# A change to a kernel

A Trainium2 kernel in raw Bass. Each change is traced through the code before it is run; then its result is given, and at the end why.

## The inputs

From the reference program:

~~~python
D_MODEL = 1024
BATCH = 1
SEQ = 1024
DEPTH = 1
DEC_BATCH = 1
DEC_SEQ = 64
PAST_LEN = 512
CHUNK = 64
D_MIX = D_MODEL
D_SSM = D_MIX // 2
D_CONV = D_MIX - D_SSM
SSM_GROUP = 16
N_SSM_GROUPS = D_SSM // SSM_GROUP
SSM_STATE = 64
CONV_WIDTH = 3
CONV_HEADS = 8
D_PROJ = D_SSM + 3 * D_CONV
N_EXPERTS = 64
TOP_K = 6
N_EXPERT_GROUPS = 8
TOPK_GROUPS = 4
D_EXPERT = 256
D_SHARED = D_EXPERT
ROUTED_SCALE = 2.5
MOE_BLOCK = 128
DEEPNORM_ALPHA = (2.0 * DEPTH) ** 0.25
DEEPNORM_BETA = (8.0 * DEPTH) ** -0.25
LN_EPS = 1e-5
RMS_EPS = 1e-6
kernel_name = 'hybrid_s5_shortconv_moe_stream'
~~~

The reference program's inputs, by name, type and shape:

~~~text
x_prompt: float32 [1, 1024, 1024]
x_sample: float32 [1, 64, 1024]
state_ssm_re: float32 [1, 1, 32, 64]
state_ssm_im: float32 [1, 1, 32, 64]
cache_conv: float32 [1, 1, 2, 512]
ln_in_g: float32 [1024]
ln_in_b: float32 [1024]
w_in: float32 [1, 1024, 2048]
lam_re: float32 [1, 32, 64]
lam_im: float32 [1, 32, 64]
log_dt: float32 [1, 32]
ssm_b_re: float32 [1, 32, 64, 16]
ssm_b_im: float32 [1, 32, 64, 16]
ssm_c_re: float32 [1, 32, 16, 64]
ssm_c_im: float32 [1, 32, 16, 64]
ssm_d: float32 [1, 512]
w_glu: float32 [1, 512, 512]
b_glu: float32 [1, 512]
conv_w: float32 [1, 3, 512]
beta_ssm: float32 [1, 512]
beta_conv: float32 [1, 512]
w_out: float32 [1, 1024, 1024]
ln1_g: float32 [1, 1024]
ln1_b: float32 [1, 1024]
w_router: float32 [1, 1024, 64]
router_bias: float32 [1, 64]
w_gate: float32 [1, 64, 1024, 256]
w_up: float32 [1, 64, 1024, 256]
w_down: float32 [1, 64, 256, 1024]
ws_gate: float32 [1, 1024, 256]
ws_up: float32 [1, 1024, 256]
ws_down: float32 [1, 256, 1024]
ln2_g: float32 [1, 1024]
ln2_b: float32 [1, 1024]
~~~

## The kernel

This version passes the check below. Parts that the changes do not touch are left out, as marked.

~~~python
from contextlib import ExitStack
import numpy as np
import concourse.bass as bass
from concourse import mybir
ALU = mybir.AluOpType
ACT = mybir.ActivationFunctionType
F32 = mybir.dt.float32
F32R = mybir.dt.float32r
I32 = mybir.dt.int32
BF16 = mybir.dt.bfloat16
P = 128
D = 1024
KD = D // P
# ... lines 14 to 16 left out
N_TILES = (N_TOK + P - 1) // P
# ... lines 18 to 21 left out
GROUPS = 32
GC = 16
STATE = 64
GT = P // GC
T = 8
NK = N_TOK // T
NKP = N_PROMPT // T
N_EXP = 64
N_EGRP = 8
TOP_GROUPS = 4
TOP_K = 6
# ... lines 33 to 36 left out
DN_SLOTS = 2
# ... lines 38 to 44 left out
ALPHA = 2.0 ** 0.25
# ... lines 46 to 57 left out
    def link(ins, sem=own):
        count[sem] = count.get(sem, 0) + 1
        ins.then_inc(sem, 1)
        eng.wait_ge(sem, count[sem])
# ... lines 62 to 70 left out
    def sb(self, name, shape, dt=F32, side=None):
        return self.ctx.enter_context(self.nc.sbuf_tensor(f"{self.stage}_{name}", shape, dt, side=side))
    def ps(self, name, shape, dt=F32):
        return self.ctx.enter_context(self.nc.psum_tensor(f"{self.stage}_{name}", shape, dt))
    def sem(self, name):
        self.sems.append(self.nc.alloc_semaphore(f"{self.stage}_{name}"))
        return self.sems[-1]
# ... lines 78 to 81 left out
def trunk_stage(nc, io, keep, co):
    with ExitStack() as ctx:
        m = Pools(nc, ctx, "trunk")
        x = m.sb("x", [P, N_TILES, D])
        lng, lnb = m.sb("lng", [P, D]), m.sb("lnb", [P, D])
# ... lines 87 to 95 left out
        par = m.sb("par", [P, 5, GROUPS])
# ... lines 97 to 148 left out
        def _(act):
# ... lines 150 to 166 left out
            def turned(i):
                for half in range(2):
# ... lines 169 to 171 left out
                    act.activation(keep.hT[:, 4 * half:4 * half + 4, i * P:i * P + w],
                                   pst[:, n % 4, :, 0:w], ACT.Copy).then_inc(s_ev, 1)
# ... lines 174 to 183 left out
            for k, dst in enumerate((co.cs, co.csw)):
                act.wait_ge(s_part, 2 + k)
                act.activation(dst[:, :], pso[:, 1 + k, :], ACT.Copy)
        @block.gpsimd
        def _(pool):
# ... lines 189 to 191 left out
            link(pool.affine_select(out=keep.ident[:, :], in_=ones_sq[:, :], compare_op=ALU.is_equal, fill=0.0,
                                    base=0, pattern=[[-1, P]], channel_multiplier=1))
# ... lines 194 to 197 left out
            link(pool.iota(fill_i[:, :], pattern=[[1, per_part]], base=ROWS, channel_multiplier=0))
# ... lines 199 to 210 left out
            link(pool.tensor_tensor(co.bbsw[:, :, :], tb_sw[:, 0], tb_sw[:, 1], ALU.subtract))
# ... lines 212 to 235 left out
        def _(v):
            link = chain(v, s_v)
            tt, ts, stt = v.tensor_tensor, v.tensor_scalar, v.scalar_tensor_tensor
            def cmul(outr, outi, ar, ai, br, bi, tmp):
# ... lines 240 to 243 left out
                tt(outr, tmp[0], tmp[1], ALU.subtract)
# ... lines 245 to 263 left out
            for k in range(2):
# ... lines 265 to 267 left out
                link(ts(n, n, ROUND, None, ALU.subtract))
# ... lines 269 to 330 left out
            link(tt(tmp[2], tmp[3], tmp[2], ALU.subtract))
# ... lines 332 to 352 left out
            link(tt(co.ah0[:, :], tmp[0], tmp[1], ALU.subtract))
# ... lines 354 to 356 left out
def mixing_stage(nc, io, keep, co):
    with ExitStack() as ctx:
        m = Pools(nc, ctx, "mix")
        RING = IN_RING
# ... lines 361 to 388 left out
        sb = m.ps("ssm", [P, 4, 512])
# ... lines 390 to 399 left out
        s_cvout, s_fin, s_finp, s_finc, s_out = m.sem("cvout"), m.sem("fin"), m.sem("finp"), m.sem("finc"), m.sem("out")
# ... lines 401 to 420 left out
        def _(sp):
# ... lines 422 to 468 left out
            for k, (re, im) in enumerate(((io.out_ssm_re_p, io.out_ssm_im_p), (io.out_ssm_re_s, io.out_ssm_im_s))):
                sp.dma_start(re[0, 0], fo[:, k, 0:STATE]).then_inc(s_out, 16)
                sp.dma_start(im[0, 0], fo[:, k, STATE:P]).then_inc(s_out, 16)
                n_out += 2
            sp.wait_ge(s_out, 16 * n_out)
# ... lines 474 to 476 left out
        def _(act):
            n = 0
            for kind, c in order:
                if kind in ("u", "v", "gb"):
                    for (lo, ln) in TOK_CHUNKS:
# ... lines 482 to 495 left out
                        act.activation(dst, src, ACT.Copy).then_inc(s_pact, 1)
                if kind == "T":
                    if c:
                        act.wait_ge(s_bu, 3 * c)
                    for h in range(2):
                        act.wait_ge(s_bpt, 2 * c + h + 1)
                        src = sb[:, h, :].rearrange("p (g q) -> p g q", g=4)
                        act.activation(bt[:, 4 * h:4 * h + 4, :], src, ACT.Copy).then_inc(s_bt, 1)
                        act.activation(btsw[:, 4 * h:4 * h + 4, 0:64], src[:, :, 64:128], ACT.Copy).then_inc(s_bt, 1)
                        act.activation(btsw[:, 4 * h:4 * h + 4, 64:128], src[:, :, 0:64], ACT.Copy).then_inc(s_bt, 1)
                if kind == "Y":
                    if c:
                        act.wait_ge(s_yout, 16 * T * c)
                    for j, (g0, gn) in enumerate(TRIPLES):
                        act.wait_ge(s_y, 3 * c + j + 1)
                        act.activation(y[:, g0:g0 + gn, :], sb[:, j, 0:gn * NK].rearrange("p (g k) -> p g k", g=gn),
                                       ACT.Copy).then_inc(s_yev, 1)
        @block.gpsimd
        def _(pool):
            link = chain(pool, s_g)
            def product(outr, outi, ar, ai, br, bi, t):
# ... lines 517 to 520 left out
                link(pool.tensor_tensor(outr, t[0], t[1], ALU.subtract))
# ... lines 522 to 547 left out
            link(pool.affine_select(out=swap[:, :], in_=swap[:, :], compare_op=ALU.not_equal, fill=-1.0,
                                    base=-64, pattern=[[-1, P]], channel_multiplier=1))
            link(pool.affine_select(out=swap[:, :], in_=swap[:, :], compare_op=ALU.not_equal, fill=1.0,
                                    base=64, pattern=[[-1, P]], channel_multiplier=1))
# ... lines 552 to 562 left out
            for c in range(KH):
# ... lines 564 to 570 left out
                for lvl in range(7):
# ... lines 572 to 576 left out
                    link(pool.tensor_tensor(cos[:, :, n:2 * n], a, b, ALU.subtract))
# ... lines 578 to 586 left out
        def _(pe):
            pn = 0
            for kind, c in order:
                if kind in column:
                    i = tiles.index((kind, c))
                    pe.wait_ge(s_w[i % RING], 16 * (i // RING + 1))
                    for lo, ln in TOK_CHUNKS:
                        if pn >= 3:
                            pe.wait_ge(*emptied[pn - 3])
                        for k in range(KD):
                            mm = pe.matmul(proj[:, pn % 3, 0:ln], win[:, i % RING, k, :], hT[:, k, lo:lo + ln],
                                           start=(k == 0), stop=(k == KD - 1))
                        mm.then_inc(s_proj, 1)
# ... lines 600 to 608 left out
                if kind == "S":
                    pe.wait_ge(s_c, c + 1)
                    for h in range(2):
                        for q in range(4):
                            gi = 4 * h + q
                            mm = pe.matmul(sb[0:GC, 2 + h, q * P:(q + 1) * P], co.bb[:, GT * c + gi, :],
                                           c1[:, gi, 0:T * GC], start=True, stop=True)
                    mm.then_inc(s_k, 1)
                    pe.wait_ge(s_bt, 6 * (c + 1))
                    pe.wait_ge(s_uin, 16 * T * (c + 1))
                    for j, (g0, gn) in enumerate(TRIPLES):
# ... lines 620 to 627 left out
                        for q in range(gn):
                            mm = pe.matmul(sb[:, b, q * NK:(q + 1) * NK], btsw[:, g0 + q, :], u[:, g0 + q, :],
                                           start=True, stop=True)
                        mm.then_inc(s_bu, 1)
                if kind == "Y":
                    pe.wait_ge(s_toep, 16 * T * (c + 1))
                    pe.wait_ge(s_rot, c + 1)
                    for j, (g0, gn) in enumerate(TRIPLES):
                        for q in range(gn):
# ... lines 637 to 639 left out
                            mm = pe.matmul(o, c2[:, gi, :], hs[:, gi, :], start=False, stop=True)
                        mm.then_inc(s_y, 1)
            pe.wait_ge(s_fin, KH)
            for k in range(2):
                pe.matmul(misc[0:GROUPS, k * P:(k + 1) * P], fin[:, k, 0, :], keep.ident[:, :], start=True, stop=False)
                mm = pe.matmul(misc[0:GROUPS, k * P:(k + 1) * P], fin[:, k, 1, :], swap[:, :], start=False, stop=True)
            mm.then_inc(s_finp, 1)
        @block.vector
        def _(v):
# ... lines 649 to 652 left out
            def coefficients(c):
# ... lines 654 to 662 left out
                link(tt(bp[:, :, :].rearrange("p g (s c) -> p g s c", c=GC), a, b, ALU.subtract), s_bp)
# ... lines 664 to 673 left out
                link(tt(c2[:, :, :].rearrange("p g (s c) -> p g s c", c=GC), a, b, ALU.subtract), s_c)
# ... lines 675 to 757 left out
def output_stage(nc, io, keep, rt):
    with ExitStack() as ctx:
# ... lines 760 to 762 left out
        w.dn_h, w.dn_l = m.sb("wd_h", [P, 2, D], F32R), m.sb("wd_l", [P, 2, D], F32R)
        w.eps = m.sb("eps", [P, 2])
        w.rr = m.sb("rr", [P, N_TILES, 2])
        with ExitStack() as early:
            a = Pools(nc, early, "out")
            w.out_h, w.out_l = (a.sb(n, [P, KD, D], F32R, "right") for n in ("wo_h", "wo_l"))
            gate_stage(nc, io, keep, w)
        rt.raw_up = rt.pool.sb("raw_up", [P, UP_SLOTS, 2, KD, D_EXP], F32, "right")
        rt.raw_dn = rt.pool.sb("raw_dn", [P, DN_SLOTS, 2, D], F32, "right")
        project_stage(nc, io, keep, w, rt)
def gate_stage(nc, io, keep, w):
    with ExitStack() as ctx:
# ... lines 775 to 783 left out
        raw = m.sb("raw", [P, 3, D])
# ... lines 785 to 802 left out
        def place(j):
            kind, k = PIECES[j]
            at = raw[:, j % 3, :]
            if kind == "out":
                return at, w.out_h[:, k, :], w.out_l[:, k, :]
            if kind == "dn":
                return at, w.dn_h[:, k, :], w.dn_l[:, k, :]
            pair = slice(2 * k, 2 * k + 2)
            return at.rearrange("p (k n) -> p k n", k=2), w.in_h[:, pair, :], w.in_l[:, pair, :]
# ... lines 812 to 814 left out
        def _(sp):
# ... lines 816 to 821 left out
            for j, (kind, k) in enumerate(PIECES):
# ... lines 823 to 827 left out
                at = place(j)[0]
# ... lines 829 to 835 left out
        def _(act):
# ... lines 837 to 850 left out
            def high(j):
                at, hi, _ = place(j)
                act.wait_ge(s_raw[j % 3], 16 * loads(j))
                scale = beta[:, j:j + 1] if PIECES[j][0] == "out" else 1.0
                act.activation(hi, at, ACT.Copy, scale=scale).then_inc(s_high, 1)
# ... lines 856 to 872 left out
        def _(pool):
# ... lines 874 to 886 left out
            for j in range(DVE_PIECES, len(PIECES)):
                at, hi, lo = place(j)
                pool.wait_ge(s_high, j + 1)
                pool.tensor_tensor(lo, at, hi.bitcast(F32), ALU.subtract).then_inc(s_low_pool, 1)
        @block.tensor
        def _(pe):
            def squares(part, tiles):
                for i in tiles:
                    mm = pe.matmul(pm[:, 2 * i + part:2 * i + part + 1], ssq[:, part, i * P:(i + 1) * P], ones[:, :],
                                   start=True, stop=True)
                return mm
# ... lines 898 to 900 left out
            for n, (ch, mo) in enumerate(glu):
# ... lines 902 to 904 left out
                for k in range(KH):
                    mm = pe.matmul(pl[:, n % 4, 0:ln], w_glu[:, k, mo * P:(mo + 1) * P],
                                   gn[:, k, lo:lo + ln], start=(k == 0), stop=(k == KH - 1))
                mm.then_inc(s_glu, 1)
# ... lines 909 to 917 left out
        def _(v):
# ... lines 919 to 930 left out
            def low(j):
                at, hi, lo = place(j)
                v.wait_ge(s_high, j + 1)
                if PIECES[j][0] == "out":
                    stt(out=lo, in0=at, scalar=beta[:, j:j + 1], in1=hi.bitcast(F32), op0=ALU.mult,
                        op1=ALU.subtract).then_inc(s_low_dve, 1)
                else:
                    tt(lo, at, hi.bitcast(F32), ALU.subtract).then_inc(s_low_dve, 1)
# ... lines 939 to 946 left out
                        low(j)
            add_square(len(glu) - 1)
            v.wait_ge(s_rt, 1)
            link(v.reciprocal(w.rr[:, :, :], w.rr[:, :, :]))
def project_stage(nc, io, keep, w, rt):
    with ExitStack() as ctx:
        m = Pools(nc, ctx, "proj")
        gT, ycT = keep.gT, keep.ycT
# ... lines 955 to 961 stand in the diff
        rs = m.sb("rs", [P, 2])
        hid_h, hid_l = m.sb("hid_h", [P, 2, P], F32R), m.sb("hid_l", [P, 2, P], F32R)
        NE, NG = N_EXP, N_EGRP
        sg, hid = res[:, 0:D_EXP], res[:, D_EXP:2 * D_EXP]
        lists = res[:, 512:512 + 2 * P].rearrange("p (s w) -> p s w", w=2)
        nblk, ends, cmp, one_e = (res[:, 768 + k * NE:768 + (k + 1) * NE] for k in range(4))
# ... lines 968 to 974 stand in the diff
        g8 = m.sb("g8", [P, NG, 8])
        gs, gl = m.sb("gs", [P, NG + TOP_GROUPS]), m.sb("gl", [P, NG + TOP_GROUPS])
        top_g, top_e, pen = m.sb("top_g", [P, 8]), m.sb("top_e", [P, 8]), m.sb("pen", [P, NG])
        wt, wsum = m.sb("wt", [P, N_TILES, NE]), m.sb("wsum", [P, 1])
        mask_b = m.sb("mask_b", [P, N_TILES, NE], BF16)
        upper, ones_b = m.sb("upper", [P, P], BF16), m.sb("ones_b", [P, P], BF16)
        first8, row = m.sb("first8", [P, 8]), m.sb("row", [P, TOP_K])
        pay = m.sb("pay", [P, N_TILES, TOP_K, 2])
        dst = m.sb("dst", [P, N_TILES, TOP_K], I32)
        eo, jo, over, before = (m.sb(n, [P, 1]) for n in ("eo", "jo", "over", "before"))
        whole, third, odd, both, in0, in1 = (m.sb(n, [P, 1]) for n in ("whole", "third", "odd", "both", "in0", "in1"))
        even_i, evens, trip = m.sb("even_i", [1, 64], I32), m.sb("evens", [1, 64]), m.sb("trip", [1, 1])
        at = m.sb("at", [P, 1], I32)
        po = m.ps("po", [P, 2, 2, 512])
        pt = m.ps("pt", [P, 2, 512])
# ... lines 990 to 997 stand in the diff
        s_up, s_silu, s_hid, s_ht, s_hh, s_hl, s_pd, s_out = (
            m.sem(n) for n in ("up", "silu", "hid", "ht", "hh", "hl", "pd", "out"))
        s_bias, s_const = m.sem("bias"), m.sem("const")
        s_mask, s_rank, s_key, s_dst, s_count, s_put = (
            m.sem(n) for n in ("mask", "rank", "key", "dst", "count", "put"))
# ... lines 1003 to 1025 stand in the diff
                for side, src in enumerate((io.w_gate, io.w_up)):
                    sp.dma_start(rt.raw_up[:, e, side, :, :],
                                 src[0, e].rearrange("(p k) n -> p k n", p=P)).then_inc(rt.up_in[e % 2], 16)
                if e < DN_SLOTS:
                    sp.dma_start(rt.raw_dn[:, e, :, :], io.w_down[0, e].rearrange("(p k) n -> p k n", p=P)).then_inc(
                        rt.down_in[e % 2], 16)
            sp.dma_start(res[:, :], io.resid[0:P, :]).then_inc(s_res, 16)
            sp.dma_start(lng[:, :], io.ln1_g[0].partition_broadcast(P)).then_inc(s_ln, 16)
            sp.dma_start(lnb[:, :], io.ln1_b[0].partition_broadcast(P)).then_inc(s_ln, 16)
            sp.dma_start(w_rt[:, :, :], io.w_router[0].rearrange("(k p) n -> p k n", p=P)).then_inc(s_wr, 16)
            sp.dma_start(bias, io.router_bias[0].partition_broadcast(P)).then_inc(s_bias, 16)
            for i in range(1, N_TILES):
                sp.wait_ge(s_z, 2 * i)
                sp.dma_start(res[:, :], io.resid[i * P:(i + 1) * P, :]).then_inc(s_res, 16)
                finished(i - 1)
# ... lines 1041 to 1056 stand in the diff
                if N_TILES + 2 > q >= 2:
                    act.wait_ge(s_po, 2 * (q - 1))
                elif q >= N_TILES + 2:
                    act.wait_ge(s_up, q - N_TILES - 1)
                if q >= N_TILES:
                    act.wait_ge(s_xt, 2 * (q - N_TILES + 1))
                n = rows_of(q)
                for part, src in enumerate((gT, ycT)):
                    act.activation(in_h[:, q % 2, KH * part:KH * (part + 1), 0:n], src[:, :, tile_of(q)],
                                   ACT.Copy).then_inc(s_inh, 1)
            def turned(i):
                for h, dst_t in enumerate((gT, ycT)):
                    act.wait_ge(s_tr, 2 * i + h + 1)
                    act.activation(dst_t[:, :, i * P:(i + 1) * P], pt[:, h, :].rearrange("p (k t) -> p k t", k=4),
                                   ACT.Copy).then_inc(s_xt, 1)
# ... lines 1072 to 1075 left out
                act.activation(x[:, i % 2, :], x[:, i % 2, :], ACT.Identity, bias=rs[:, 1:2],
                               scale=rs[:, 0:1]).then_inc(s_nm, 1)
            def gate(i):
                act.wait_ge(s_rl, i + 1)
                if i >= 2:
                    act.wait_ge(s_chosen, i - 1)
                act.activation(sc[:, i % 2, :], pm[:, 0:NE], ACT.Sigmoid).then_inc(s_lg, 1)
            def residual(i):
                act.wait_ge(s_res, 16 * (i + 1))
# ... lines 1085 to 1093 stand in the diff
                    act.wait_ge(s_hid, j)
                else:
                    act.wait_ge(s_z, 2 * N_TILES)
                act.activation(sg, po[:, 0, j % 2, 0:D_EXP], ACT.Silu).then_inc(s_silu, 1)
            def hid_high(j):
                act.wait_ge(s_ht, j + 1)
                if j:
                    act.wait_ge(s_pd, j)
                act.activation(hid_h[:, :, :], pm[:, 128:384].rearrange("p (k t) -> p k t", k=2),
# ... lines 1103 to 1110 stand in the diff
                if i >= 2:
                    turned(i - 2)
                if i:
                    normalise(i - 1)
                    residual(i)
                if i >= 2:
                    gate(i - 2)
                in_high(i + 1)
                if i:
# ... lines 1120 to 1143 left out
        def _(pool):
            link = chain(pool, s_pool)
            bound = pool.to_reg(SLOT_ROWS - 1)
            link(pool.memset(ones_b[:, :], 1.0))
            link(pool.affine_select(out=upper[:, :], in_=ones_b[:, :], compare_op=ALU.is_gt, fill=0.0, base=0,
                                    pattern=[[1, P]], channel_multiplier=-1))
            link(pool.iota(dst[:, 0, :], pattern=[[0, TOP_K]], base=0, channel_multiplier=1))
            link(pool.tensor_copy(row[:, :], dst[:, 0, :]))
            link(pool.memset(sel[:, NE:], BIG))
            link(pool.memset(gs[:, NG:], BIG))
            link(pool.memset(top_g[:, :], BIG))
            link(pool.memset(top_e[:, :], BIG))
            link(pool.iota(even_i[:, :], pattern=[[2, 64]], base=1, channel_multiplier=0))
            link(pool.tensor_scalar(evens[:, :], even_i[:, :], 0.5, None, ALU.add))
# ... lines 1158 to 1172 stand in the diff
                                    in_=io.slots.rearrange("(r s) w -> r (s w)", s=P),
                                    in_offset=bass.IndirectOffsetOnAxis(ap=at[:, 0:1], axis=0)).then_inc(s_lists, 16)
            pool.wait_ge(s_lists, 16)
        @block.tensor
        def _(pe):
            def split_product(out, a, b, free):
                (ah, al), (bh, bl) = a, b
                terms = [(s[:, k, :], t[:, k, free]) for k in range(ah.shape[1])
                         for s, t in ((ah, bh), (ah, bl), (al, bh))]
                for i, (s, t) in enumerate(terms):
                    mm = pe.matmul(out, s, t, start=(i == 0), stop=(i == len(terms) - 1))
                return mm
            def project(i, h):
# ... lines 1186 to 1189 left out
                for part in range(2):
                    ks = slice(KH * part, KH * (part + 1))
                    mm = split_product(po[:, n % 2, part, :], (in_h[:, i % 2, ks, :], in_l[:, i % 2, ks, :]),
                                       (w.out_h[:, ks, :], w.out_l[:, ks, :]), slice(512 * h, 512 * (h + 1)))
                mm.then_inc(s_po, 1)
# ... lines 1195 to 1202 left out
                    tr.then_inc(s_tr, 1)
            def route(i):
                pe.wait_ge(s_xt, 2 * i + 2)
                if i:
                    pe.wait_ge(s_lg, i)
                else:
                    pe.wait_ge(s_wr, 16)
                for k in range(KD):
                    src = (gT, ycT)[k // KH]
# ... lines 1212 to 1228 stand in the diff
                pe.wait_ge(s_xt, 2 * N_TILES)
                for j in range(N_TILES):
                    mm = pe.matmul(pt[:, 0, 0:NE], ones_b[:, :], mask_b[:, j, :], start=(j == 0),
                                   stop=(j == N_TILES - 1))
                mm.then_inc(s_count, 1)
            def up(j):
                q = N_TILES + j
                pe.wait_ge(s_inl, q + 1)
                if j < 2:
                    pe.wait_ge(s_z, 2 * LAST + 1)
                else:
                    pe.wait_ge(s_hid, j - 1)
                split_product(po[:, 0, j % 2, :], (in_h[:, q % 2, :, :], in_l[:, q % 2, :, :]), (w.in_h, w.in_l),
                              slice(0, 2 * D_EXP)).then_inc(s_up, 1)
# ... lines 1243 to 1251 left out
            def down(j):
                pe.wait_ge(s_hl, j + 1)
                if j:
                    pe.wait_ge(s_out, j)
                else:
                    pe.wait_ge(s_z, 2 * N_TILES)
                for h in range(2):
                    mm = split_product(po[:, 1, h, :], (hid_h, hid_l), (w.dn_h, w.dn_l), slice(512 * h, 512 * (h + 1)))
                mm.then_inc(s_pd, 1)
            def turn_tables():
                pe.wait_ge(s_eo, 1)
                for k, col in enumerate((in0, in1, third, odd)):
                    tr = pe.transpose(pt[0:1, 0, k * P:(k + 1) * P], col[:, 0:1], keep.ident[:, :])
                tr.then_inc(s_t, 1)
            def turn_lists():
                pe.wait_ge(s_lists, 16)
                for k in range(2):
                    tr = pe.transpose(pt[:, 1, k * P:(k + 1) * P], lists[:, :, k], keep.ident[:, :])
                tr.then_inc(s_turned, 1)
            for i in range(N_TILES):
# ... lines 1272 to 1282 stand in the diff
            turn_x(LAST)
            down(0)
            route(LAST)
            turn_hid(1)
            for j in range(2, N_TILES):
# ... lines 1288 to 1301 stand in the diff
            tt, ts, stt = v.tensor_tensor, v.tensor_scalar, v.scalar_tensor_tensor
            def in_low(q):
                n = rows_of(q)
                for part, src in enumerate((gT, ycT)):
                    ks = slice(KH * part, KH * (part + 1))
                    v.wait_ge(s_inh, 2 * q + part + 1)
                    low = tt(in_l[:, q % 2, ks, 0:n], src[:, :, tile_of(q)], in_h[:, q % 2, ks, 0:n].bitcast(F32),
                             ALU.subtract)
                low.then_inc(s_inl, 1)
            def total(i, h):
                n = 2 * i + h
                cols = slice(512 * h, 512 * (h + 1))
                if h == 0:
                    v.wait_ge(s_alpha, i + 1)
                    if i >= 2:
                        v.wait_ge(s_tr, 2 * (i - 1))
                        v.wait_ge(s_tok[i % 2], 16 * (i // 2))
                        v.wait_ge(s_ax, i - 1)
                v.wait_ge(s_po, n + 1)
                z = x[:, i % 2, cols]
                link(stt(out=z, in0=po[:, n % 2, 0, :], scalar=w.rr[:, i, 0:1], in1=res[:, cols],
                         op0=ALU.mult, op1=ALU.add))
                link(stt(out=z, in0=po[:, n % 2, 1, :], scalar=w.rr[:, i, 1:2], in1=z, op0=ALU.mult, op1=ALU.add), s_z)
# ... lines 1325 to 1337 left out
            def choose_groups(i):
# ... lines 1339 to 1342 left out
                link(tt(sel[:, 0:NE], sc[:, i % 2, :], bias, ALU.add))
                per = NE // NG
# ... lines 1345 to 1352 left out
                sel3 = sel[:, 0:NE].rearrange("p (g e) -> p g e", g=NG)
                link(tt(sel3, sel3, bc(pen[:, :], 2, per), ALU.add))
            def choose_experts(i):
                link(v.max(first8[:, :], sel[:, 0:NE]))
                link(v.tensor_copy(top_e[:, 0:TOP_K], first8[:, 0:TOP_K]))
                link(v.match_replace(left[:, :], top_e[:, :], sel[:, :], TAKEN))
                link(ts(mask_b[:, i, :], left[:, 0:NE], TAKEN / 2, None, ALU.is_lt))
                if i == LAST:
                    link(v.memset(mask_b[LAST_ROWS:P, i, :], 0.0))
                v.sem_inc(s_mask, 1)
                own = wt[:, i, :]
                link(tt(own, sc[:, i % 2, :], mask_b[:, i, :], ALU.mult))
                link(v.reduce_sum(wsum[:, :], own, axis=mybir.AxisListType.X))
# ... lines 1366 to 1378 stand in the diff
                link(tt(eq, eq, bc(wt[:, i, :], 1, TOP_K), ALU.mult))
                link(v.reduce_sum(pay[:, i, :, 1], eq, axis=mybir.AxisListType.X))
                link(ts(pay[:, i, :, 0], row[:, :], float(i * P), None, ALU.add))
                link(ts(dst[:, i, :], first8[:, 0:TOP_K], -1.0, float(NO_SLOT), ALU.mult, ALU.add), s_dst)
            def hidden(j):
                v.wait_ge(s_silu, j + 1)
                if j:
                    v.wait_ge(s_ht, j)
                tt(hid, sg, po[:, 0, j % 2, D_EXP:], ALU.mult).then_inc(s_hid, 1)
            def hid_low(j):
                v.wait_ge(s_hh, j + 1)
                tt(hid_l[:, :, :], pm[:, 128:384].rearrange("p (k t) -> p k t", k=2), hid_h[:, :, :].bitcast(F32),
                   ALU.subtract).then_inc(s_hl, 1)
            def block_rows():
                link(v.memset(one_e, 1.0))
                v.wait_ge(s_count, 1)
                link(ts(nblk, pt[:, 0, 0:NE], 1.0 / P, 0.5 - 0.5 / P, ALU.mult, ALU.add))
                link(ts(nblk, nblk, ROUND, None, ALU.add))
                link(ts(nblk, nblk, ROUND, None, ALU.subtract))
# ... lines 1398 to 1403 left out
                link(tt(jo[:, :], row[:, 0:1], before[:, :], ALU.subtract))
                link(tt(over[:, :], row[:, 0:1], ends[:, NE - 1:NE], ALU.is_ge))
                link(ts(eo[:, :], eo[:, :], float(NE - 1), None, ALU.min))
# ... lines 1407 to 1410 left out
            def block_counts():
                for slot, n in ((third, UP_SLOTS), (odd, 2)):
                    link(ts(whole[:, :], eo[:, :], 1.0 / n, 0.5 / n - 0.5, ALU.mult, ALU.add))
                    link(ts(whole[:, :], whole[:, :], ROUND, None, ALU.add))
                    link(ts(whole[:, :], whole[:, :], ROUND, None, ALU.subtract))
# ... lines 1416 to 1419 left out
                link(tt(evens[:, :], evens[:, :], ends[0:1, NE - 1:NE].to_broadcast([1, 64]), ALU.is_lt))
                link(v.reduce_sum(trip[:, :], evens[:, :], axis=mybir.AxisListType.X))
                link(ts(trip[:, :], trip[:, :], 2.0, -float(BEFORE), ALU.mult, ALU.add))
            def write_tables():
                v.tensor_copy(rt.tab[0:1, 4, 0:NE], ends[0:1, :])
                v.tensor_copy(rt.tab[0:1, 4, NE:NE + 1], trip[:, :])
                v.wait_ge(s_t, 1)
                v.tensor_copy(rt.tab[0:1, 0:4, :], pt[0:1, 0, :].rearrange("p (k n) -> p k n", k=4))
            in_low(0)
            for i in range(N_TILES):
                if i:
                    total(i - 1, 1)
                if i >= 3:
                    choose_experts(i - 3)
                if i:
                    norm(i - 1)
                    gain(i - 1)
                total(i, 0)
# ... lines 1438 to 1443 stand in the diff
            in_low(LAST + 2)
# ... lines 1445 to 1487 stand in the diff
        raw_up, raw_dn = rt.raw_up, rt.raw_dn
        up_h, up_l = m.sb("up_h", [P, 2, 2, KD, D_EXP], F32R), m.sb("up_l", [P, 2, 2, KD, D_EXP], F32R)
        idx_g, idx_s = m.sb("idx_g", [P, 2], I32), m.sb("idx_s", [P, 2], I32)
        xg = m.sb("xg", [P, 2, D])
        x_h, x_l = m.sb("x_h", [P, 2, KD, P], F32R), m.sb("x_l", [P, 2, KD, P], F32R)
        sg = m.sb("sg", [P, 2, D_EXP])
        hid = m.sb("hid", [P, 2, D_EXP])
        dn_h, dn_l = m.sb("dn_h", [P, 2, 2, D], F32R), m.sb("dn_l", [P, 2, 2, D], F32R)
        hid_h, hid_l = m.sb("hid_h", [P, 2, 2, P], F32R), m.sb("hid_l", [P, 2, 2, P], F32R)
        y = m.sb("y", [P, 2, D])
# ... lines 1498 to 1516 left out
        def wait(eng, sem, value):
            if not isinstance(value, int) or value > 0:
                eng.wait_ge(sem, value)
        def known(n, first):
            return not isinstance(n, int) or n >= first
# ... lines 1522 to 1533 left out
        def at(n):
            return slice(n, n + 1) if isinstance(n, int) else bass.ds(n, 1)
# ... lines 1536 to 1541 left out
        def _(sp):
# ... lines 1543 to 1558 left out
            AHEAD = UP_SLOTS + DN_SLOTS
            LOOP = UP_SLOTS * DN_SLOTS
# ... lines 1561 to 1570 left out
            for e in range(N_EXP - UP_SLOTS, N_EXP):
                down(e, e % 2, ends(e - DN_SLOTS))
        @block.scalar
        def _(act):
            def up_high(n, par, slot, half):
                act.activation(up_h[:, par, half, :, :],
                               raw_up[:, bass.ds(slot, 1), half, :, :].rearrange("p a k n -> p (a k) n"),
                               ACT.Copy).then_inc(up_h_done, 1)
# ... lines 1579 to 1592 left out
            def y_out(n, par):
                wait(act, down_done, n + 1)
                wait(act, added[par], dma_count(n - 2, par) if not isinstance(n, int) else 16 * (n // 2))
                act.activation(y[:, par, :].rearrange("p (h n) -> p h n", h=2), p_dn[:, :, :], ACT.Copy).then_inc(y_act, 1)
            def x_high(n, par):
                wait(act, x_turned, n + 1)
                wait(act, up_done, n - 1)
                for h in range(2):
                    act.activation(x_h[:, par, 4 * h:4 * h + 4, :], p_tr[:, h, :].rearrange("p (k t) -> p k t", k=4),
                                   ACT.Copy).then_inc(xh_done, 1)
            def hid_high(n, par):
                wait(act, hid_turned, n + 1)
                wait(act, down_done, n - 1)
                act.activation(hid_h[:, par, :, :], p_ht[:, 0:2 * P].rearrange("p (k t) -> p k t", k=2),
                               ACT.Copy).then_inc(hidh_done, 1)
            def down_high(n, par):
                in0, in1 = arrivals(act, n)
                slot = entry(act, ODD, n, DN_SLOTS - 1)
# ... lines 1611 to 1615 left out
                act.activation(dn_h[:, par, :, :], raw_dn[:, bass.ds(slot, 1), :, :].rearrange("p a k n -> p (a k) n"),
                               ACT.Copy).then_inc(dn_h_done, 1)
            def body(n, par, more):
                if isinstance(n, int) and n == 0:
# ... lines 1620 to 1640 left out
        def _(pool):
# ... lines 1642 to 1650 left out
            def scatter(n, par):
# ... lines 1652 to 1655 left out
                pool.indirect_dma_start(out=io.acc[par], in_=y[:, par, :], in_offset=None,
# ... lines 1657 to 1659 left out
            def body(n, par, more):
                if isinstance(n, int) and n == 0:
# ... lines 1662 to 1676 left out
        def _(pe):
            def up(n, par):
                wait(pe, xl_done, n + 1)
                wait(pe, up_l_done, n + 1)
                wait(pe, hid_done, n - 1)
                terms = [(x[:, par, k, :], w[:, par, :, k, :]) for k in range(KD)
                         for x, w in ((x_h, up_h), (x_h, up_l), (x_l, up_h))]
                for i, (x, w) in enumerate(terms):
                    mm = pe.matmul(p_gu[:, par, :].rearrange("p (a n) -> p a n", a=2), x, w, start=(i == 0), stop=(i == len(terms) - 1))
                mm.then_inc(up_done, 1)
            def down(n, par):
# ... lines 1688 to 1690 left out
                for h in range(2):
# ... lines 1692 to 1694 left out
                    for i, (a, w) in enumerate(terms):
                        mm = pe.matmul(p_dn[:, h, :], a, w, start=(i == 0), stop=(i == len(terms) - 1))
                mm.then_inc(down_done, 1)
            def turn_x(n, par):
                wait(pe, gathered[par], dma_count(n, par))
                wait(pe, xl_done, n)
                for k in range(KD):
                    tr = pe.transpose(p_tr[:, k // 4, (k % 4) * P:(k % 4 + 1) * P], xg[:, par, k:D:KD],
                                      keep.ident[:, :])
                tr.then_inc(x_turned, 1)
            def turn_hid(n, par):
                wait(pe, hid_done, n + 1)
                wait(pe, hidl_done, n)
                for k in range(2):
                    tr = pe.transpose(p_ht[:, k * P:(k + 1) * P], hid[:, par, k:D_EXP:2], keep.ident[:, :])
                tr.then_inc(hid_turned, 1)
# ... lines 1711 to 1718 stand in the diff
                    turn_x(n + 2, par)
                if known(n, 2):
                    down(n - 2, par)
            second, last = over_blocks(pe, body)
            turn_hid(last, 0)
            down(second, 1)
            down(last, 0)
        @block.vector
        def _(v):
            tt, stt = v.tensor_tensor, v.scalar_tensor_tensor
            def hidden(n, par):
                wait(v, silu_done, n + 1)
                wait(v, hid_turned, n - 1)
                stt(out=hid[:, par, :], in0=sg[:, par, :], scalar=rt.wgt[:, at(n)], in1=p_gu[:, par, D_EXP:],
                    op0=ALU.mult, op1=ALU.mult).then_inc(hid_done, 1)
            def up_low(n, par, halves=(0, 1)):
                slot = entry(v, THIRD, n, UP_SLOTS - 1)
                for half in halves:
                    wait(v, up_h_done, n * 2 + (half + 1))
                    low = tt(up_l[:, par, half, :, :],
                             raw_up[:, bass.ds(slot, 1), half, :, :].rearrange("p a k n -> p (a k) n"),
                             up_h[:, par, half, :, :].bitcast(F32), ALU.subtract)
                if 1 in halves:
                    low.then_inc(up_l_done, 1)
            def x_low(n, par):
                for h in range(2):
                    wait(v, xh_done, n * 2 + (h + 1))
                    low = tt(x_l[:, par, 4 * h:4 * h + 4, :], p_tr[:, h, :].rearrange("p (k t) -> p k t", k=4),
                             x_h[:, par, 4 * h:4 * h + 4, :].bitcast(F32), ALU.subtract)
                low.then_inc(xl_done, 1)
            def hid_low(n, par):
                wait(v, hidh_done, n + 1)
                tt(hid_l[:, par, :, :], p_ht[:, 0:2 * P].rearrange("p (k t) -> p k t", k=2),
                   hid_h[:, par, :, :].bitcast(F32), ALU.subtract).then_inc(hidl_done, 1)
            def down_low(n, par):
                slot = entry(v, ODD, n, DN_SLOTS - 1)
                wait(v, dn_h_done, n + 1)
                tt(dn_l[:, par, :, :], raw_dn[:, bass.ds(slot, 1), :, :].rearrange("p a k n -> p (a k) n"),
                   dn_h[:, par, :, :].bitcast(F32), ALU.subtract).then_inc(dn_l_done, 1)
            def body(n, par, more):
                if isinstance(n, int) and n == 0:
# ... lines 1760 to 1762 left out
                hidden(n, par)
                if known(n, 1):
                    hid_low(n - 1, 1 - par)
# ... lines 1766 to 1774 left out
            hid_low(last, 0)
            down_low(last, 0)
def final_stage(nc, io, keep):
    with ExitStack() as ctx:
        m = Pools(nc, ctx, "final")
        x, x2 = m.sb("x", [P, N_TILES, D]), m.sb("x2", [P, N_TILES, D])
        lng, lnb = m.sb("lng", [P, D]), m.sb("lnb", [P, D])
# ... lines 1782 to 1785 left out
        s_lng, s_lnb, s_eps, s_sum, s_mean, s_square, s_neg, s_std, s_y, s_out, s_v = (
# ... lines 1787 to 1789 left out
        def _(sp):
            for i in range(N_TILES):
                for half, dst in enumerate((x, x2)):
                    sp.dma_start(dst[:, i, :], io.acc[half][i * P:(i + 1) * P, :]).then_inc(s_x[i], 16)
# ... lines 1794 to 1797 left out
            for i in range(N_TILES):
                sp.wait_ge(s_y, i + 1)
                if i < N_TILES - 1:
                    sp.dma_start(io.out_y_p[0, i * P:(i + 1) * P, :], x[:, i, :]).then_inc(s_out, 16)
                else:
                    sp.dma_start(io.out_y_s[0], x[0:LAST_ROWS, i, :]).then_inc(s_out, 16)
            sp.wait_ge(s_out, 16 * N_TILES)
# ... lines 1805 to 1808 left out
        def _(act):
            act.wait_ge(s_eps, 1)
            act.activation(warm[:, :], eps[:, :], ACT.Sqrt)
            for i in range(N_TILES):
# ... lines 1813 to 1815 left out
                act.activation(neg[:, i:i + 1], sums[:, i:i + 1], ACT.Copy, scale=-1.0 / D).then_inc(s_neg, 1)
# ... lines 1817 to 1820 left out
                act.activation(rs[:, i:i + 1], squares[:, i:i + 1], ACT.Sqrt, bias=eps[:, 0:1],
                               scale=1.0 / D).then_inc(s_std, 1)
# ... lines 1823 to 1842 left out
def build(nc, args):
    io = Names()
    io.x_prompt, io.x_sample, io.state_ssm_re = args["x_prompt"], args["x_sample"], args["state_ssm_re"]
    io.state_ssm_im, io.cache_conv, io.ln_in_g = args["state_ssm_im"], args["cache_conv"], args["ln_in_g"]
    io.ln_in_b, io.w_in, io.lam_re = args["ln_in_b"], args["w_in"], args["lam_re"]
    io.lam_im, io.log_dt, io.ssm_b_re = args["lam_im"], args["log_dt"], args["ssm_b_re"]
    io.ssm_b_im, io.ssm_c_re, io.ssm_c_im = args["ssm_b_im"], args["ssm_c_re"], args["ssm_c_im"]
    io.ssm_d, io.w_glu, io.b_glu = args["ssm_d"], args["w_glu"], args["b_glu"]
    io.conv_w, io.beta_ssm, io.beta_conv = args["conv_w"], args["beta_ssm"], args["beta_conv"]
    io.w_out, io.ln1_g, io.ln1_b = args["w_out"], args["ln1_g"], args["ln1_b"]
    io.w_router, io.router_bias, io.w_gate = args["w_router"], args["router_bias"], args["w_gate"]
    io.w_up, io.w_down, io.ws_gate = args["w_up"], args["w_down"], args["ws_gate"]
    io.ws_up, io.ws_down, io.ln2_g = args["ws_up"], args["ws_down"], args["ln2_g"]
    io.ln2_b, io.out_y_p, io.out_y_s = args["ln2_b"], args["out_y_p"], args["out_y_s"]
    io.out_ssm_re_p, io.out_ssm_im_p, io.out_conv_p = args["out_ssm_re_p"], args["out_ssm_im_p"], args["out_conv_p"]
    io.out_ssm_re_s, io.out_ssm_im_s, io.out_conv_s = args["out_ssm_re_s"], args["out_ssm_im_s"], args["out_conv_s"]
    def dram(name, shape):
        return nc.dram_tensor(name, shape, F32, kind="Internal").ap()
    io.resid = dram("resid", (ROWS, D))
    io.ud = dram("ud", (D_HALF, N_TOK))
    io.yd = dram("yd", (D_HALF, N_TOK))
    io.slots = dram("slots", (SLOT_ROWS, 2))
    io.tok = dram("tok", (ROWS, D))
    io.acc = [dram("acc0", (ROWS, D)), dram("acc1", (ROWS, D))]
# ... lines 1867 to 1935 left out
~~~

## The check

Each version is built for the chip and then run in the instruction-level simulator with its race detector on. The run must end, and the outputs must be finite and agree with the reference within bounds. A version can fail by a data race, a semaphore race, a deadlock, NaN or inf, wrong values, a read of memory that it has not written, or a refusal by the build. The simulator fills memory that was never written with NaN and refuses most reads of bytes that still belong to an earlier tile.

## Change 1, to the kernel above

~~~diff
--- before.py
+++ after.py
@@ -955,7 +955,7 @@
         lng, lnb = m.sb("lng", [P, D]), m.sb("lnb", [P, D])
         in_h, in_l = m.sb("in_h", [P, 2, KD, P], F32R), m.sb("in_l", [P, 2, KD, P], F32R)
         res = m.sb("res", [P, D])
-        x, ax = m.sb("x", [P, 2, D]), m.sb("ax", [P, D])
+        x, ax = m.sb("x", [P, 2, D]), m.sb("ax", [P, 2, D])
         w_rt = m.sb("w_rt", [P, KD, N_EXP])
         stats = m.sb("stats", [P, 2, 6])
         mv = m.sb("mv", [P, 2])
@@ -968,7 +968,7 @@
         spare = keep.small[:, :]
         eq = spare[:, 0:TOP_K * NE].rearrange("p (k e) -> p k e", k=TOP_K)
         sc = spare[:, TOP_K * NE:(TOP_K + 2) * NE].rearrange("p (a e) -> p a e", a=2)
-        keys = spare[:, (TOP_K + 2) * NE:(TOP_K + 4) * NE].rearrange("p (a e) -> p a e", a=2)
+        key = spare[:, (TOP_K + 2) * NE:(TOP_K + 3) * NE]
         bias, base = spare[:, (TOP_K + 4) * NE:(TOP_K + 5) * NE], m.sb("base", [P, NE])
         base_i = spare[:, 0:NE].bitcast(I32)
         sel, left = m.sb("sel", [P, NE + 2]), m.sb("left", [P, NE + 2])
@@ -990,8 +990,8 @@
         pg = m.ps("pg", [P, 512])
         pm = m.ps("pm", [P, 512])
         s_ln, s_v, s_pool = m.sem("ln"), m.sem("vch"), m.sem("poolch")
-        s_res, s_alpha, s_ax, s_acc = (m.sem(n) for n in ("res", "alpha", "ax", "acc"))
-        s_tok = [m.sem("tok0"), m.sem("tok1")]
+        s_res, s_alpha, s_ax = (m.sem(n) for n in ("res", "alpha", "ax"))
+        s_tok, s_acc = [m.sem("tok0"), m.sem("tok1")], [m.sem("acc0"), m.sem("acc1")]
         s_inh, s_inl, s_po, s_z, s_zd, s_std, s_rstd, s_nm, s_gain, s_x = (
             m.sem(n) for n in ("inh", "inl", "po", "z", "zd", "std", "rstd", "nm", "gain", "x"))
         s_tr, s_xt, s_wr, s_rl, s_lg, s_chosen = (m.sem(n) for n in ("tr", "xt", "wr", "rl", "lg", "chosen"))
@@ -1003,23 +1003,21 @@
         s_at, s_eo, s_t, s_lists, s_turned = (m.sem(n) for n in ("at", "eo", "t", "lists", "turned"))
         block = ctx.enter_context(nc.Block())
         LAST = N_TILES - 1
-        PAIRS = (N_TILES + 1) // 2
         def rows_of(q):
             return LAST_ROWS if q == LAST else P
         def tile_of(q):
             return slice(q % N_TILES * P, q % N_TILES * P + rows_of(q))
-        def pair(n):
-            return range(2 * n, min(2 * n + 2, N_TILES))
         @block.sync
         def _(sp):
             def store(j):
                 sp.wait_ge(s_out, j + 1)
-                sp.dma_start(io.acc[0][j * P:(j + 1) * P, :], ax[:, :]).then_inc(s_acc, 16)
+                q = N_TILES + j
+                sp.dma_start(io.acc[0][j * P:(j + 1) * P, :], ax[:, q % 2, :]).then_inc(s_acc[q % 2], 16)
             def finished(i):
                 sp.wait_ge(s_x, i + 1)
                 sp.dma_start(io.tok[i * P:(i + 1) * P, :], x[:, i % 2, :]).then_inc(s_tok[i % 2], 16)
                 sp.wait_ge(s_ax, i + 1)
-                sp.dma_start(io.acc[1][i * P:(i + 1) * P, :], ax[:, :]).then_inc(s_acc, 16)
+                sp.dma_start(io.acc[1][i * P:(i + 1) * P, :], ax[:, i % 2, :]).then_inc(s_acc[i % 2], 16)
             def prefetch(e):
                 if e >= 2:
                     sp.wait_ge(rt.up_in[e % 2], 32 * (e // 2) + 32 * (e % 2))
@@ -1041,16 +1039,18 @@
             sp.sem_inc(rt.up_in[1], 32)
             sp.sem_inc(rt.down_in[1], 16)
             sp.wait_ge(s_po, 2 * N_TILES)
-            for e in range(DN_SLOTS):
-                prefetch(e)
+            prefetch(0)
             finished(LAST)
-            for j in range(N_TILES):
+            store(0)
+            prefetch(1)
+            for j in range(1, N_TILES):
                 store(j)
-                if j == 1:
-                    prefetch(DN_SLOTS)
+                if j == 3:
+                    prefetch(2)
             for k in range(2):
                 sp.wait_ge(s_tok[k], 16 * len(range(k, N_TILES, 2)))
-            sp.wait_ge(s_acc, 16 * 2 * N_TILES)
+            for k in range(2):
+                sp.wait_ge(s_acc[k], 16 * N_TILES)
         @block.scalar
         def _(act):
             def in_high(q):
@@ -1085,9 +1085,9 @@
                 act.mul(res[:, :], res[:, :], ALPHA).then_inc(s_alpha, 1)
             def scaled(i):
                 act.wait_ge(s_x, i + 1)
-                if i:
-                    act.wait_ge(s_acc, 16 * i)
-                act.mul(ax[:, :], x[:, i % 2, :], ALPHA).then_inc(s_ax, 1)
+                if i >= 2:
+                    act.wait_ge(s_acc[i % 2], 16 * (i // 2))
+                act.mul(ax[:, i % 2, :], x[:, i % 2, :], ALPHA).then_inc(s_ax, 1)
             def silu(j):
                 act.wait_ge(s_up, j + 1)
                 if j:
@@ -1103,8 +1103,9 @@
                                ACT.Copy).then_inc(s_hh, 1)
             def shared(j):
                 act.wait_ge(s_pd, j + 1)
-                act.wait_ge(s_acc, 16 * (N_TILES + j))
-                act.activation(ax[:, :].rearrange("p (h n) -> p h n", h=2), po[:, 1, :, :], ACT.Copy).then_inc(s_out, 1)
+                q = N_TILES + j
+                act.wait_ge(s_acc[q % 2], 16 * (q // 2))
+                act.activation(ax[:, q % 2, :].rearrange("p (h n) -> p h n", h=2), po[:, 1, :, :], ACT.Copy).then_inc(s_out, 1)
             in_high(0)
             residual(0)
             for i in range(N_TILES):
@@ -1158,15 +1159,21 @@
             link(pool.iota(base_i, pattern=[[-P * SLOT_SETS, NE]], base=NO_SLOT, channel_multiplier=0))
             pool.tensor_copy(base[:, :], base_i).then_inc(s_const, 1)
             pool.wait_ge(s_ln, 32)
-            for i in range(N_TILES):
+            def offset(i):
                 pool.wait_ge(s_gain, i + 1)
                 pool.tensor_tensor(x[:, i % 2, :], x[:, i % 2, :], lnb[:, :], ALU.add).then_inc(s_x, 1)
-            for i in range(N_TILES):
+            def put(i):
                 pool.wait_ge(s_dst, i + 1)
                 for k in range(TOP_K):
                     pool.indirect_dma_start(out=io.slots, in_=pay[:, i, k, :], in_offset=None,
                                             out_offset=bass.IndirectOffsetOnAxis(ap=dst[:, i, k:k + 1], axis=0),
                                             bounds_check=bound, oob_is_err=False).then_inc(s_put, 16)
+            for i in range(N_TILES):
+                offset(i)
+                if i >= 3:
+                    put(i - 3)
+            for i in range(N_TILES - 3, N_TILES):
+                put(i)
             pool.wait_ge(s_at, 1)
             pool.wait_ge(s_put, 16 * TOP_K * N_TILES)
             pool.indirect_dma_start(out=lists.rearrange("p s w -> p (s w)"), out_offset=None,
@@ -1212,17 +1219,15 @@
                     mm = pe.matmul(pm[:, 0:NE], src[:, k % KH, i * P:(i + 1) * P], w_rt[:, k, :], start=(k == 0),
                                    stop=(k == KD - 1))
                 mm.then_inc(s_rl, 1)
-            def rank(n):
-                if n == 0:
+            def rank(i):
+                if i == 0:
                     pe.wait_ge(s_const, 1)
                 else:
-                    pe.wait_ge(s_key, n)
-                for i in pair(n):
-                    pe.wait_ge(s_mask, i + 1)
-                    out = pg[:, i % 2 * NE:(i % 2 + 1) * NE]
-                    mm = pe.matmul(out, upper[:, :], mask_b[:, i, :], start=True, stop=(i == 0))
-                    for j in range(i):
-                        mm = pe.matmul(out, ones_b[:, :], mask_b[:, j, :], start=False, stop=(j == i - 1))
+                    pe.wait_ge(s_key, i)
+                pe.wait_ge(s_mask, i + 1)
+                mm = pe.matmul(pg[:, 0:NE], upper[:, :], mask_b[:, i, :], start=True, stop=(i == 0))
+                for j in range(i):
+                    mm = pe.matmul(pg[:, 0:NE], ones_b[:, :], mask_b[:, j, :], start=False, stop=(j == i - 1))
                 mm.then_inc(s_rank, 1)
             def count():
                 pe.wait_ge(s_mask, N_TILES)
@@ -1272,11 +1277,13 @@
                 project(i, 0)
                 if i >= 2:
                     route(i - 2)
+                if i >= 4:
+                    rank(i - 4)
                 project(i, 1)
                 if i:
                     turn_x(i - 1)
             up(0)
-            rank(0)
+            rank(LAST - 3)
             route(LAST - 1)
             turn_hid(0)
             up(1)
@@ -1288,14 +1295,14 @@
                 up(j)
                 if j == 4:
                     count()
-                if 1 <= j - 2 < PAIRS:
-                    rank(j - 2)
+                if j <= 4:
+                    rank(LAST - 4 + j)
                 if j == LAST:
                     turn_tables()
+                    turn_lists()
                 down(j - 1)
                 turn_hid(j)
             down(LAST)
-            turn_lists()
         @block.vector
         def _(v):
             link = chain(v, s_v)
@@ -1366,13 +1373,9 @@
                 link(ts(wsum[:, :], wsum[:, :], 1e-30, None, ALU.max))
                 link(v.reciprocal(wsum[:, :], wsum[:, :]))
                 link(ts(own, own, wsum[:, 0:1], ROUTED_SCALE, ALU.mult, ALU.mult), s_chosen)
-            def take_ranks(n):
-                v.wait_ge(s_rank, n + 1)
-                for i in pair(n):
-                    took = tt(keys[:, i % 2, :], base[:, :], pg[:, i % 2 * NE:(i % 2 + 1) * NE], ALU.subtract)
-                link(took, s_key)
             def place(i):
-                key = keys[:, i % 2, :]
+                v.wait_ge(s_rank, i + 1)
+                link(tt(key, base[:, :], pg[:, 0:NE], ALU.subtract), s_key)
                 link(tt(key, key, mask_b[:, i, :], ALU.mult))
                 link(v.max(first8[:, :], key))
                 link(tt(eq, bc(key, 1, TOP_K), bc(first8[:, 0:TOP_K], 2, NE), ALU.is_equal))
@@ -1438,6 +1441,8 @@
                 in_low(i + 1)
                 if i >= 2:
                     choose_groups(i - 2)
+                if i >= 4:
+                    place(i - 4)
             total(LAST, 1)
             choose_experts(LAST - 2)
             norm(LAST)
@@ -1445,43 +1450,43 @@
             gain(LAST)
             hidden(0)
             hid_low(0)
-            take_ranks(0)
             choose_groups(LAST - 1)
             in_low(LAST + 3)
             choose_experts(LAST - 1)
             hidden(1)
             hid_low(1)
             in_low(LAST + 4)
-            place(0)
+            place(LAST - 3)
             choose_groups(LAST)
             hidden(2)
             hid_low(2)
             in_low(LAST + 5)
             choose_experts(LAST)
-            place(1)
+            place(LAST - 2)
             hidden(3)
-            for n in (1, 2, 3):
-                j = n + 2
-                hid_low(j)
-                in_low(LAST + 3 + j)
-                take_ranks(n)
-                for i in pair(n):
-                    place(i)
-                hidden(j + 1)
-            hid_low(LAST - 2)
-            in_low(LAST + 1 + LAST)
-            take_ranks(PAIRS - 1)
+            hid_low(3)
+            in_low(LAST + 6)
+            place(LAST - 1)
+            hidden(4)
+            hid_low(4)
+            in_low(LAST + 7)
             place(LAST)
+            hidden(5)
+            hid_low(5)
+            in_low(LAST + 8)
             block_rows()
-            hidden(LAST - 1)
-            hid_low(LAST - 1)
+            hidden(6)
+            hid_low(6)
+            in_low(LAST + 9)
             block_counts()
+            hidden(7)
+            hid_low(7)
             write_tables()
-            hidden(LAST)
-            hid_low(LAST)
             v.wait_ge(s_turned, 1)
             v.tensor_copy(rt.idx, pt[:, 1, 0:P])
             v.tensor_copy(rt.wgt, pt[:, 1, P:2 * P])
+            hidden(LAST)
+            hid_low(LAST)
 def expert_stage(nc, io, keep, rt):
     with ExitStack() as ctx:
         m = Pools(nc, ctx, "moe")
@@ -1711,8 +1716,9 @@
             def body(n, par, more):
                 if isinstance(n, int) and n == 0:
                     turn_x(0, 0)
+                up(n, par)
+                if isinstance(n, int) and n == 0:
                     turn_x(1, 1)
-                up(n, par)
                 if known(n, 1):
                     turn_hid(n - 1, 1 - par)
                 if more:
~~~

### Trace

1. Hunks in order.
- `ax` becomes `[P, 2, D]`, 4096 more bytes per partition.
- `keys` (2×64 columns) becomes `key`, 64 columns of `keep.small`.
- `s_acc` becomes a list of two semaphores.
- `store`, `finished`, `scaled` and `shared` index `ax` and `s_acc` by parity.
- The SP tail reorders `prefetch`, `finished(LAST)` and `store`.
- Pool interleaves `offset(i)` with `put(i - 3)`.
- `rank` goes per tile, writing `pg[:, 0:NE]`. It now runs inside the PE tile loop, and `turn_lists` moves to j == LAST.
- Vector folds `take_ranks` into `place`, runs `place(i - 4)` in the loop and gets a new tail.
- In the expert stage `up(0)` precedes `turn_x(1, 1)`.

2. Numbers: 1088 tokens give N_TILES = 9, LAST = 8, LAST_ROWS = 64. UP_SLOTS is taken as 3, since `third` pairs with it.

3. Do the `s_acc` counts match? Use q of `ax` goes to slot q % 2.
- `scaled(2)` waits `s_acc[0]` ≥ 16, which is the store of tile 0. `scaled(3)` waits `s_acc[1]` ≥ 16. `scaled(8)` waits `s_acc[0]` ≥ 64, stores 0, 2, 4, 6.
- `shared(0)` has q = 9 and waits `s_acc[1]` ≥ 64, stores 1, 3, 5, 7. `shared(1)` waits `s_acc[0]` ≥ 80, including tile 8. `shared(8)` has q = 17 and waits `s_acc[1]` ≥ 128, the uses 1 to 15.
- Each wait equals everything previously issued on that slot, and the next store there is issued only after the new `s_ax` or `s_out`. No second DMA can fill the count early, the shared-semaphore hazard the Trainium skill's DMA page describes.
- The final waits of 144 match nine uses per slot.

4. SP tail. `raw_up` and `raw_dn` take the right side where `out_h` and `out_l` lay. `sp.wait_ge(s_po, 2 * N_TILES)` still precedes `prefetch(0)`, so every projection has read its weights. `prefetch(2)` waits `up_in[0]` ≥ 32, met by the two loads of `prefetch(0)`. `store(0)` needs `shared(0)`, hence `down(0)` and 64 on `s_acc[1]`; `finished(7)` was issued in the SP loop. No circle appears.

5. Rank against place on `pg`.
- `rank(0)` waits `s_const` and `s_mask` ≥ 1. `rank(i)` waits `s_key` ≥ i, incremented by the `tt(key, base, pg...)` that finished reading `pg`.
- `place(i)` waits `s_rank` ≥ i + 1. Writer and reader of the bank alternate strictly, so no collision.
- The start flag falls on the first matmul of each group, and only one group is open in the bank.
- Older columns `mask_b[:, j]` are covered by the cumulative `s_mask`.

6. Does the tile loop deadlock? Trip i = 4.
- PE runs `project(4,0)`, `route(2)`, `rank(0)`, `project(4,1)`, `turn_x(3)`. `rank(0)` needs mask 0, from `choose_experts(0)` in vector trip 3.
- Vector trip 4 ends with `choose_groups(2)` and `place(0)`. The latter needs `rank(0)`, which needs nothing later from vector.
- Trip 5: `rank(1)` needs key 1 (vector trip 4) and mask 2 (`choose_experts(1)`, trip 4). `in_low(6)` precedes `place(1)`, so `project(6,0)` is not starved.
- Trip 8: `rank(4)` needs key 4 and mask 5, both from trip 7.

7. Pool. `put(0)` now sits before `offset(4)`. `place(0)` needs `total(4,0)`, which waits for `s_tr` ≥ 6, `s_tok[0]` ≥ 32 and `s_ax` ≥ 3, all resting on tiles 0 to 2, already offset. `gain(4)` comes in vector trip 5, after `place(0)`. At the end `offset(8)` follows `put(4)`, whose `place(4)` is in trip 8, ahead of `gain(8)`. `put(5)` to `put(8)` follow all offsets. Each `put` reads its own `pay[:, i]` and `dst[:, i]`, and the 54 increments are waited for as a total.

8. Early use of shared bytes. `base_i` overlaps `eq`. `eq` is first written after `place(0)` has waited on `s_rank`, which rests on `s_const`, incremented by the copy out of `base_i`. `dst[:, 0]` and `row` are also linked before it. `first8` is shared by `choose_experts` and `place`, both on the vector with `link` waits. Some lines of `choose_groups` are left out; they run on the same engine.

9. Tail, PE and vector together.
- `rank(5)` needs key 5 (`place(4)`) and mask 6, both from trip 8.
- j = 2: `rank(6)` needs `place(5)`, reached after `in_low(12)`, whose high part waits only for `up(1)`.
- j = 3: `rank(7)` needs `place(6)`, after `hid_low(2)` and `choose_experts(8)`; `turn_hid(2)` and `route(8)` are issued earlier.
- j = 4: `count` needs mask 9, set before `place(6)`. `rank(8)` needs `place(7)`, before `hidden(4)` on vector.
- `place(8)` comes after `hid_low(4)`, when `rank(8)` has been issued.
- `in_low` covers 10 to 17, one each, and `hidden(0)` to `hidden(8)` all appear.

10. End of the stage. At j = 8 PE does `up(8)` (low part 18, `s_hid` ≥ 7), `turn_tables`, `turn_lists`, `down(7)`. Vector runs `hid_low(7)`, `write_tables`, waits `s_turned`, copies, then `hidden(8)`. `turn_hid(8)` follows `turn_lists` on PE, so no loop. The list DMA needs `s_at` and all puts, neither of which uses `hidden(8)`. `turn_lists` writes `pt[:, 1]` while vector reads `pt[0:1, 0]`: separate 2 KiB banks. The previous reader of `pt[:, 1]`, `turned(8)`, is covered by `s_xt` ≥ 18 in `count`. The exact lines incrementing `s_at` and `s_eo` are left out, inside `block_rows` and `block_counts` by position, both before `write_tables`.

11. Space: does `ax` fit? Visible project tiles and the likely `w` and right-side tiles come to roughly 170,450 bytes. `gT` and `ycT` would add about 36,864, and `ident`, `small` and the tables several thousand. That is near 212,992 (208 KiB), but declarations of `keep` and `rt` are left out, so no total can be formed. This stays an open risk.

12. Expert stage: `up(0)` waits `xl_done` ≥ 1 and `up_l_done` ≥ 1, then `turn_x(1,1)`. If the vector prologue put `x_low(1)` before `up_low(0)`, or ACT put `x_high(1)` before `up_high(0)`, this would hang. Those lines (1760 to 1762, from 1620) are left out. The printed waits alone form no circle, since `turn_x(1)` needs only the gather and `xl_done` ≥ 1. `p_gu` and `p_tr` are separate tensors.

13. Weighing. No printed line yields a fault. The remaining risks are the unseen expert prologues (hang) and the space total (refusal). The riskiest new access is the per-tile reuse of `pg[:, 0:NE]`, closed by `pe.wait_ge(s_key, i)`. The forecast is a pass.

Verdict before the run: it passes the check (chance of passing: 83 in 100).

### Result

The version passed the check. It also gave the right result on a Trainium2 chip.

## Why change 1 passed

A near version deadlocked:

~~~text
DeadlockException: Deadlock detected!
simulate(): machine quiescent with 18 timeline(s) still parked — deadlock:
  core 0 I-3195: parked on SemWait { wait: SyncWait { sync_type: semaphore, id: 137, ant_name: Some("proj_out"), wait_mode: sem_ge_imm, wait_value: Some(1), wait_reg: None }, receive_overhead_ns: 0 }
  core 0 I-3403: parked on SemWait { wait: SyncWait { sync_type: semaphore, id: 124, ant_name: Some("proj_tr"), wait_mode: sem_ge_imm, wait_value: Some(17), wait_reg: None }, receive_overhead_ns: 8 }
[cut]
~~~

From that version to this one:

~~~diff
--- before.py
+++ after.py
@@ -1288,5 +1288,4 @@
             turn_hid(0)
             up(1)
-            rank(LAST - 2)
             turn_x(LAST)
             down(0)
@@ -1295,9 +1294,8 @@
             for j in range(2, N_TILES):
                 up(j)
-                if j == 2:
-                    rank(LAST - 1)
                 if j == 4:
                     count()
-                    rank(LAST)
+                if j <= 4:
+                    rank(LAST - 4 + j)
                 if j == LAST:
                     turn_tables()
~~~

The most fragile point is where `rank(6)` to `rank(8)` sit on the in-order PE queue. `rank(6)` waits `s_key` ≥ 6, incremented by `place(LAST - 3)`. On the vector engine that comes after `hid_low(1)`, which needs `hid_high(1)`, whose `act.wait_ge(s_ht, j + 1)` needs `turn_hid(1)`. The line `if j <= 4: rank(LAST - 4 + j)` first issues `rank(6)` at j = 2, after `turn_hid(1)`. `rank(7)` likewise follows `turn_hid(2)`, and `rank(8)` follows `turn_hid(3)`.

The near version put `rank(LAST - 2)` right after `up(1)`, ahead of `turn_x(LAST)`, `down(0)` and `turn_hid(1)`, so PE and vector wait on each other. The message fits. `proj_tr` ≥ 17 is the first wait of `turned(8)`, fed by `turn_x(LAST)`. `proj_out` ≥ 1 is likely `store(0)`, which needs `down(0)`. Both sit behind the parked `rank(6)`; the PE wait itself is in the cut part.

Its `rank(LAST - 1)` at j = 2 would close a second circle: `place(6)` follows `hid_low(2)`, while `turn_hid(2)` ends that trip (not run alone). The rule comes from the code's wait and issue order; the message confirms the deadlock.

The trace in hindsight. The forecast was right. Step 9 decided it, and its placements for j = 3 and j = 4 hold. At j = 2 it says the high part of `in_low(12)` "waits only for `up(1)`". False: `in_high(12)` waits `s_up` ≥ 2 and also `s_xt` ≥ 8. The step also leaves out the gate that matters for `rank(6)`: `hid_low(1)`, fed by `turn_hid(1)`. Step 13 names reuse of `pg[:, 0:NE]` as riskiest; `pe.wait_ge(s_key, i)` does close that race, but that same wait made the near version hang. The counts of steps 3, 4, 6, 7 and 10 recount correctly. Step 11 (space, an estimate) and step 12 (expert prologues) rested on left-out lines; the pass and the chip run settle both doubts.

To carry over. When a blocking step is moved on an in-order engine queue, list everything the other engine does before the awaited increment, and check that each item this queue must feed is issued ahead of the moved wait. Here that means checking each `rank(i)` against the `turn_hid` that precedes `place(i - 1)`.
